# A change to a kernel

A Trainium2 kernel in Tile. Each change is traced through the code before it is run; then its result is given, and at the end why.

## The inputs

From the reference program:

~~~python
D_MODEL = 1024
BATCH = 1
SEQ = 1024
DEPTH = 1
MEM_LEN = 256
MIX_W = 512
N_BRANCH = 3
CONV_K = 3
SB_HEADS = 8
SB_HEAD_DIM = MIX_W // SB_HEADS
SB_BLOCK = 128
RWKV_HEADS = 8
RWKV_HEAD = MIX_W // RWKV_HEADS
DECAY_LORA = 64
ICLR_LORA = 64
GATE_LORA = 128
VRES_LORA = 32
DECAY_SCALE = math.exp(-0.5)
CA_HEADS = 4
CA_HEAD_DIM = D_MODEL // CA_HEADS
FFN_DIM = 2816
FFN_CONV_K = 3
RMS_EPS = 1e-6
GN_EPS = 64e-5
CONV_COLS = 3 * MIX_W
SB_COLS = 3 * MIX_W
GATE_COLS = N_BRANCH * D_MODEL
RWKV_COLS = 3 * MIX_W + DECAY_LORA + ICLR_LORA + GATE_LORA
COMB_COLS = CONV_COLS + SB_COLS + GATE_COLS + RWKV_COLS
OFF_SB = CONV_COLS
OFF_GATE = OFF_SB + SB_COLS
OFF_RWKV = OFF_GATE + GATE_COLS
kernel_name = "hybrid_gated_conv_stickbreak_rwkv7_block"
_drawn_inputs = setup_inputs
def setup_inputs(seed: int = 0) -> dict:
    key = jax.random.key(seed)
    ks = iter(jax.random.split(key, 48))
    def nrm(shape, scale):
        return jax.random.normal(next(ks), shape, jnp.float32) * scale
    def gain(shape):
        return 1.0 + nrm(shape, 0.02)
    L, Lv, D, W, F = DEPTH, DEPTH - 1, D_MODEL, MIX_W, FFN_DIM
    return {
        "x": nrm((BATCH, SEQ, D), 1.0),
        "mem": nrm((BATCH, MEM_LEN, D), 1.0),
        "norm_mix": gain((L, D)),
        "w_comb": nrm((L, D, COMB_COLS), D ** -0.5),
        "conv_w": nrm((L, CONV_K, W), 0.5),
        "mu_rwkv": jax.random.uniform(next(ks), (L, RWKV_COLS), jnp.float32),
        "w0": 0.5 + nrm((L, W), 0.5),
        "w_lora": nrm((L, DECAY_LORA, W), 0.1),
        "a0": nrm((L, W), 0.3),
        "a_lora": nrm((L, ICLR_LORA, W), 0.1),
        "g_lora": nrm((L, GATE_LORA, W), GATE_LORA ** -0.5),
        "k_k": 1.0 + nrm((L, W), 0.1),
        "k_a": 1.0 + nrm((L, W), 0.1),
        "r_k": nrm((L, RWKV_HEADS, RWKV_HEAD), 0.1),
        "lnx_w": gain((L, W)),
        "lnx_b": nrm((L, W), 0.02),
        "w_vres": nrm((Lv, D, VRES_LORA), D ** -0.5),
        "mu_vres": jax.random.uniform(next(ks), (Lv, VRES_LORA), jnp.float32),
        "v0": nrm((Lv, W), 0.3),
        "v_lora": nrm((Lv, VRES_LORA, W), 0.1),
        "branch_proj": nrm((L, N_BRANCH, W, D), W ** -0.5),
        "gate_b": nrm((L, N_BRANCH, D), 0.01),
        "w_mix_out": nrm((L, D, D), D ** -0.5),
        "norm_ca": gain((L, D)),
        "norm_mem": gain((L, D)),
        "ca_wq": nrm((L, D, D), D ** -0.5),
        "ca_wkv": nrm((L, D, 2 * D), D ** -0.5),
        "ca_wo": nrm((L, D, D), D ** -0.5),
        "norm_ffn": gain((L, D)),
        "ffn_up": nrm((L, D, 2 * F), D ** -0.5),
        "ffn_conv_w": nrm((L, FFN_CONV_K, 2 * F), 0.5),
        "ffn_conv_b": nrm((L, 2 * F), 0.02),
        "ffn_down": nrm((L, F, D), F ** -0.5),
        "norm_final": gain((D,)),
    }
def setup_inputs(seed=0):
    import zlib
    import numpy as np
    out = dict(_drawn_inputs(seed))
    spreads = {}
    factors = {'norm_mix': 2.794,
     'k_k': 8.0,
     'lnx_w': 8.0,
     'lnx_b': 8.0,
     'gate_b': 8.0,
     'norm_ca': 8.0,
     'norm_mem': 8.0,
     'norm_ffn': 5.396,
     'ffn_conv_b': 5.024,
     'norm_final': 2.842}
    for name, (base, spread) in spreads.items():
        noise = np.random.default_rng([zlib.crc32(name.encode()), seed]).standard_normal(out[name].shape)
        drawn = base * np.exp(spread * noise) if base else spread * noise
        out[name] = jnp.asarray(drawn.astype(out[name].dtype))
    for name, factor in factors.items():
        out[name] = (out[name] * factor).astype(out[name].dtype)
    return out
~~~

## The kernel

This version passes the check below. Parts that the changes do not touch are left out, as marked.

~~~python
import math
from contextlib import ExitStack
import concourse.bass as bass
import concourse.tile as tile
from concourse import mybir
from concourse.masks import make_identity
F32 = mybir.dt.float32
F32R = mybir.dt.float32r
AF = mybir.ActivationFunctionType
ALU = mybir.AluOpType
PSUM = bass.MemoryType.PSUM
DRAM = bass.MemoryType.DRAM
P = 128
D = 1024
T = 1024
KD = D // P
W = 512
MEM = 256
FF = 2816
NF = FF // P
NT = T // P
# ... lines 22 to 24 left out
OFF_SB = 3 * W
OFF_GATE = 6 * W
OFF_RWKV = OFF_GATE + 3 * D
SEG = 256
NSEG = T // SEG
CH = 64
CPS = SEG // CH
RIGHT = "right"
# ... lines 33 to 41 stand in the diff
POOL_T = ("t1", "t3", "t4")
AHEAD_TILES = 2
GROUPS = (2, 2, 3, 3, 3, 4, 4)
def hybrid_block(tc, A, out):
    nc = tc.nc
    v_, s_, g_, pe = nc.vector, nc.scalar, nc.gpsimd, nc.tensor
    dma = nc.sync.dma_start
    root = ExitStack()
    class Lined:
        def __init__(self, inner):
            self.inner = inner
        def tile(self, shape, dtype, **kw):
            if math.prod(shape[1:]) % LINE:
                kw["padded_shape"] = [shape[0], -(-shape[1] // LINE) * LINE]
            return self.inner.tile(shape, dtype, **kw)
    def pool(stack, name, bufs=1, space=None, side=None):
        kw = dict(name=name, bufs=bufs)
        if side is not None:
            kw["side"] = side
        if space is not None:
            kw["space"] = space
        if space is not DRAM:
            kw["reuse_waits"] = "tile"
        made = stack.enter_context(tc.tile_pool(**kw))
        return Lined(made) if space is None else made
    def f32(ap):
        return ap.bitcast(F32)
    with root:
        edge = root.enter_context(tc.tile_pool(name="edge", bufs=1, side=RIGHT))
        v_.memset(edge.tile([P, EDGE], F32, name="edge"), 0.0)
        const = pool(root, "const")
        pd = pool(root, "pd", 2, PSUM)
        pq = pool(root, "pq", 4, PSUM)
        dram = pool(root, "dram", 1, DRAM)
        def PD():
            return pd.tile([P, 1024], F32, name="pd")
        def PQ():
# ... lines 79 to 84 stand in the diff
        bon_d = dram.tile([P, 4, T], F32, name="bon_d")
        g_d = dram.tile([P, 4, T], F32, name="g_d")
        mk_d = dram.tile([P, 8, MEM], F32, name="mk_d")
        h_d = dram.tile([NT, P, D], F32, name="h_d")
        hid_d = dram.tile([NF, P, T], F32, name="hid_d")
        mv_d = dram.tile([P, 2, D], F32, name="mv_d")
        ident = const.tile([P, P], F32, name="ident")
        make_identity(nc, ident)
        mix = ExitStack()
        mcon = pool(mix, "mconst")
# ... lines 95 to 98 left out
        gm = mcon.tile([P, P], F32, name="gm")
        g_.memset(gm, 1.0)
        for r0 in (0, 64):
# ... lines 102 to 140 left out
        def col(name, j):
            return prm[:, OF[name] + j:OF[name] + j + 1]
# ... lines 143 to 163 left out
        def norm_T(pl, xts, gb, hi, lo, ahead=1, on_pool=()):
            ready = []
            for i in range(len(xts) + ahead):
# ... lines 167 to 182 left out
                for b in range(2):
                    ps = PQ()
                    for j in range(4):
                        pe.transpose(out=ps[:, j * P:(j + 1) * P],
                                     in_=xs[:, (4 * b + j) * P:(4 * b + j + 1) * P],
                                     identity=ident)
# ... lines 189 to 192 left out
        def split_tile(pl, src, shape, lo_e="dve", tag="w", parts=2, rbufs=3):
            lo = pl.tile(shape, F32R, name=tag + "l")
            hi = pl.tile(shape, F32R, name=tag + "h")
            n = shape[1] // parts
            for q in range(parts):
                sl = slice(q * n, (q + 1) * n)
                raw = pl.tile([P, n] + list(shape[2:]), F32, name=tag + "r", bufs=rbufs)
                with tc.high_priority(offset=400):
                    dma(raw, src[:, sl])
                with tc.high_priority(offset=100):
                    s_.copy(hi[:, sl], raw)
                    (v_ if lo_e == "dve" else g_).tensor_tensor(lo[:, sl], raw, f32(hi[:, sl]),
                                                                ALU.subtract)
            return hi, lo
        def dense_fm(ps, wh, wl, xh, xl, nk, kw, half_outer=False):
            def three(k, h):
                o = ps[:, h * 512:(h + 1) * 512]
                pe.matmul(o, wh(k), xh(k, h), start=k == 0, stop=False)
                pe.matmul(o, wh(k), xl(k, h), start=False, stop=False)
                pe.matmul(o, wl(k), xh(k, h), start=False, stop=k == nk - 1)
            if half_outer:
                for h in range(2):
                    for k in range(nk):
                        three(k, h)
            else:
                for k in range(nk):
                    for h in range(2):
                        o = ps[:, h * 512:(h + 1) * 512]
                        pe.matmul(o, wh(k), xh(k, h), start=k == 0, stop=False)
                        pe.matmul(o, wh(k), xl(k, h), start=False, stop=False)
# ... lines 223 to 228 stand in the diff
        xn_lo = xnp.tile([P, KD, T], F32R, name="xn_lo")
        w_comb = A["w_comb"][0].rearrange("(k p) c -> p k c", p=P)
        def proj(pl, c0, half_outer=False, **kw):
            wh, wl = split_tile(pl, w_comb[:, :, c0:c0 + P], [P, KD, P], **kw)
            ps = PD()
            dense_fm(ps, lambda k: wh[:, k, :], lambda k: wl[:, k, :],
                     lambda k, h: xn_hi[:, k, h * 512:(h + 1) * 512],
                     lambda k, h: xn_lo[:, k, h * 512:(h + 1) * 512], KD, None, half_outer)
            return ps
        wf = pool(mix, "wf", 2)
        mst = ExitStack()
        mnp = pool(mst, "memn", side=RIGHT)
        mT = mnp.tile([P, KD, MEM], F32R, name="mT_hi")
        mTl = mnp.tile([P, KD, MEM], F32R, name="mT_lo")
        with ExitStack() as st:
            sp = pool(st, "start")
            xts = [sp.tile([P, D], F32, name="xt", bufs=8) for _ in range(NT)]
# ... lines 246 to 261 left out
        with ExitStack() as st:
            wp = wf
            kp = pool(st, "kp", 1)
# ... lines 265 to 269 left out
            def stacked(r0, tag):
                hi = kp.tile([P, W], F32R, name=tag + "h")
# ... lines 272 to 283 left out
            bmr = kp.tile([P, P], F32R, name="bmr")
# ... lines 285 to 295 left out
            xl = shifted(12, 12, "r", half_outer=True)
# ... lines 297 to 299 left out
            for x, r0 in ((xw, 0), (xa, 64)):
                src = xl[r0:r0 + 64, :]
                s_.copy(x[r0:r0 + 64, :], src)
                v_.tensor_tensor(x[64 - r0:128 - r0, :], src, f32(x[r0:r0 + 64, :]), ALU.subtract)
            xg = shifted(13, 13, "r", half_outer=True)
            s_.activation(xg, xg, AF.Sigmoid)
            xgh = kp.tile([P, T], F32R, name="rkh")
            xgl = kp.tile([P, T], F32R, name="rkl")
            s_.copy(xgh, xg)
            v_.tensor_tensor(xgl, xg, f32(xgh), ALU.subtract)
            def small(use, *terms):
                for h in range(2):
                    tk = slice(h * 512, (h + 1) * 512)
                    ps = PQ()
                    for i, (w, x) in enumerate(terms):
                        pe.matmul(ps, w, x[:, tk], start=i == 0, stop=i == len(terms) - 1)
                    use(tk, ps)
            for p in range(4):
                cs_ = slice(p * P, (p + 1) * P)
                gt = kp.tile([P, T], F32, name="gt", bufs=2)
# ... lines 320 to 325 stand in the diff
                small(lambda t, ps: s_.activation(sg[:, t], ps, AF.Sigmoid, bias=col("w0", p)),
                      (ww[0][:, cs_], xw), (ww[1][:, cs_], xw))
                a = kp.tile([P, T], F32, name="a", bufs=2)
                small(lambda t, ps: s_.activation(a[:, t], ps, AF.Sigmoid, bias=col("a0", p)),
                      (wa[0][:, cs_], xa), (wa[1][:, cs_], xa))
                cs = kp.tile([P, T], F32, name="cs")
                v_.tensor_tensor_scan(cs, rm, sg, 0.0, ALU.mult, ALU.add)
                v_.tensor_tensor(sg, cs, sg, ALU.subtract)
                s_.activation(sg, sg, AF.Exp, scale=-DS)
                Pt = kp.tile([P, T], F32, name="Pt")
                s_.activation(Pt, cs, AF.Exp, scale=-DS)
                s_.activation(cs, cs, AF.Exp, scale=DS)
                v_.tensor_copy(PC[:, p, :], Pt.rearrange("p (c t) -> p c t", t=CH)[:, :, CH - 1])
                AR = kp.tile([P, 16, 2, CH], F32, name="AR")
                BK = kp.tile([P, 16, 2, CH], F32, name="BK")
# ... lines 341 to 346 stand in the diff
                for hf in range(2):
                    ps = PQ()
                    for q in range(4):
                        tt = 4 * hf + q
                        pe.transpose(out=ps[:, q * P:(q + 1) * P], in_=kkr[:, tt * P:(tt + 1) * P],
                                     identity=ident)
                    sq = kp.tile([P, 8, 64], F32, name="sq", bufs=2)
                    s_.activation(sq.rearrange("p a t -> p (a t)"), ps, AF.Square)
                    v_.reduce_sum(out=nv[:, 8 * hf:8 * hf + 8], in_=sq, axis=AX)
                nr = kp.tile([P, 16], F32, name="nr", bufs=2)
                s_.activation(nr, nv, AF.Sqrt)
                v_.tensor_scalar(nr, nr, 1e-30, None, ALU.max)
                ni = kp.tile([P, 16], F32, name="ni", bufs=2)
                v_.reciprocal(ni, nr)
                v_.tensor_tensor(ni, nv, ni, ALU.mult)
                v_.tensor_tensor(nr, nr, ni, ALU.add)
# ... lines 363 to 365 left out
                for hf in range(2):
                    ps = PQ()
                    for q in range(4):
                        tt = 4 * hf + q
                        pe.transpose(out=ps[:, q * P:(q + 1) * P],
                                     in_=bc[:, 2 * tt:2 * tt + 2, :].rearrange("p a b -> p (a b)"),
                                     identity=ident)
# ... lines 373 to 375 left out
                g_.tensor_tensor(kkr, kkr, a, ALU.mult)
                v_.scalar_tensor_tensor(BK[:, :, 0, :], c3(kkr), -1.0, c3(cs), ALU.mult, ALU.mult)
                v_.tensor_scalar(a, a, -1.0, col("k_a", p), ALU.add, ALU.mult)
                v_.scalar_tensor_tensor(k, a, 1.0, k, ALU.add, ALU.mult)
                g_.tensor_tensor(BK[:, :, 1, :], c3(k), c3(cs), ALU.mult)
# ... lines 381 to 383 left out
                g_.tensor_tensor(AR[:, :, 1, :], c3(r), c3(Pt), ALU.mult)
                dma(AR_d[:, :, p].rearrange("s p c x t -> p s (c x t)"),
                    AR.rearrange("p (s c) x t -> p s (c x t)", s=NSEG))
                rk = kp.tile([P, T], F32, name="bc")
                v_.scalar_tensor_tensor(rk, r, col("r_k", p), k, ALU.mult, ALU.mult)
                rkh = kp.tile([P, T], F32R, name="rkh")
                rkl = kp.tile([P, T], F32R, name="rkl")
                s_.copy(rkh, rk)
# ... lines 392 to 422 stand in the diff
            ps = PD()
            o = ps[:, 0:MEM]
            for k in range(KD):
                pe.matmul(o, wh[:, k, :], mT[:, k, :], start=k == 0, stop=False)
                pe.matmul(o, wh[:, k, :], mTl[:, k, :], start=False, stop=False)
                pe.matmul(o, wl[:, k, :], mT[:, k, :], start=False, stop=k == KD - 1)
            t = ftp.tile([P, T], F32, name="ft")
            s_.copy(t[:, 0:MEM], o)
            dma(mk_d[:, c, :], t[:, 0:MEM])
        def mem_v_tile(c):
            cs = slice(D + c * 256, D + (c + 1) * 256)
            w2 = [split_tile(wf, wkv[:, 4 * b:4 * b + 4, cs], [P, 4, 256], lo_e="pool")
                  for b in range(2)]
            ps = PD()
            for m in range(2):
                o = ps[:, m * 256:(m + 1) * 256]
                mc = slice(m * P, (m + 1) * P)
                for k in range(KD):
                    wh, wl = w2[k // 4]
                    pe.matmul(o, mT[:, k, mc], wh[:, k % 4, :], start=k == 0, stop=False)
                    pe.matmul(o, mT[:, k, mc], wl[:, k % 4, :], start=False, stop=False)
                    pe.matmul(o, mTl[:, k, mc], wh[:, k % 4, :], start=False, stop=k == KD - 1)
# ... lines 445 to 459 stand in the diff
            v_.memset(S, 0.0)
            def group_norm(yt, t0):
                tk = slice(t0, t0 + P)
                mn = rp.tile([P, 8], F32, name="mn", bufs=2)
                v_.reduce_sum(out=mn, in_=yt, axis=AX)
                v_.tensor_scalar(mn, mn, 1.0 / 64, None, ALU.mult)
                v_.tensor_tensor(yt, yt, mn[:, :, None].to_broadcast([P, 8, 64]), ALU.subtract)
# ... lines 467 to 470 left out
                v_.tensor_scalar(nv, nv, 1.0 / 64, GN_EPS, ALU.mult, ALU.add)
                nr = rsqrt(rp, nv, 8)
                v_.tensor_tensor(yt, yt, nr[:, :, None].to_broadcast([P, 8, 64]), ALU.mult)
                ps = PQ()
                for pr in range(4):
                    pe.transpose(out=ps[:, pr * P:(pr + 1) * P],
                                 in_=yt[:, 2 * pr:2 * pr + 2, :].rearrange("p a b -> p (a b)"),
                                 identity=ident)
                bon = rp.tile([P, 4, P], F32, name="bon")
                dma(bon, bon_d[:, :, tk])
                gt = rp.tile([P, 4, P], F32, name="gt")
                dma(gt, g_d[:, :, tk])
                z = rp.tile([P, 4, P], F32, name="z")
                for pr in range(4):
                    s_.activation(z[:, pr, :], ps[:, pr * P:(pr + 1) * P], AF.Identity,
                                  scale=col("lnx_w", pr), bias=col("lnx_b", pr))
# ... lines 487 to 489 left out
            def prepare(s):
# ... lines 491 to 498 left out
                for c in range(CPS):
                    for hf in range(2):
                        ps = PQ()
                        for q in range(4):
                            r0, pr = 64 * hf, q
# ... lines 504 to 572 left out
            def chunk(s, c, seg, v3, S, yt):
# ... lines 574 to 597 left out
                X = rp.tile([64, 8, 64], F32, name="X")
# ... lines 599 to 612 left out
                po = PQ()
# ... lines 614 to 619 left out
                r0 = 64 * (c % 2)
# ... lines 621 to 623 left out
            for _ in solve(0, seg, inv):
                pass
            combine(seg, *inv)
            for s in range(NSEG):
                v3 = values(s)
                nxt, inv = None, []
                steps = iter(())
                if s + 1 < NSEG:
                    nxt = prepare(s + 1)
                    steps = solve(s + 1, nxt, inv)
                for c in range(CPS):
                    if c % 2 == 0:
                        yt = rp.tile([P, 8, 64], F32, name="yt", bufs=2)
                    S = chunk(s, c, seg, v3, S, yt)
                    for _ in range(SOLVE_STEPS):
                        next(steps, None)
                    if c % 2 == 1:
                        group_norm(yt, s * SEG + (c - 1) * CH)
# ... lines 642 to 714 stand in the diff
                elif n == 640:
                    cuts = [(0, 384), (384, 640)]
                else:
                    cuts = [(0, 512), (512, n)]
                for c0, c1 in cuts:
                    ps = PQ()
                    o = ps[:, 0:c1 - c0]
                    pe.matmul(o, qh[:, i * P:(i + 1) * P], ks[:, c0:c1], start=True, stop=False)
                    pe.matmul(o, ql[:, i * P:(i + 1) * P], ks[:, c0:c1], start=False, stop=True)
                    e = min(c1, n)
                    s_.activation(Z[:, c0:e], ps[:, 0:e - c0], AF.Sigmoid)
                    s_.activation(B[:, c0:e], ps[:, 0:e - c0], AF.Sigmoid, scale=-1.0)
                if i % 2 == 0:
                    g_.memset(Z[:, n:n + P], 0.0)
                for t, fv in ((Z, 0.0), (B, 1.0)):
                    g_.affine_select(out=t[:, n - P:n], in_=t[:, n - P:n],
                                     compare_op=ALU.is_gt, fill=fv, base=0,
                                     pattern=[[-1, P]], channel_multiplier=1)
                v_.tensor_tensor_scan(B[:, 0:n][:, ::-1], B[:, 0:n][:, ::-1],
# ... lines 734 to 741 stand in the diff
                        for i2 in range(2):
                            pe.transpose(out=ps[:, j2 * 256 + i2 * P:j2 * 256 + i2 * P + P],
                                         in_=Zs[i2][:, j * P:(j + 1) * P], identity=ident)
                    ah = sp.tile([P, 512], F32R, name="ah", bufs=3)
# ... lines 746 to 751 stand in the diff
                        sl = slice(j2 * 256, j2 * 256 + 256)
# ... lines 753 to 758 stand in the diff
                v_.tensor_tensor(yo[a0:a0 + 64, m * 256:(m + 1) * 256],
                                 po[a0:a0 + 64, 0:256], tp[a0:a0 + 64], ALU.add)
# ... lines 761 to 770 stand in the diff
                        Zs = []
# ... lines 772 to 805 stand in the diff
            for i in order:
                ps = PD()
                tk = slice(i * P, (i + 1) * P)
                for k in range(n):
                    (ah, al), (wh, wl) = acts[k], ws[k]
                    for c in range(2):
                        cs = slice(c * 512, (c + 1) * 512)
                        pe.matmul(ps[:, cs], ah[:, tk], wh[:, cs], start=k == 0, stop=False)
                        pe.matmul(ps[:, cs], ah[:, tk], wl[:, cs], start=False, stop=False)
                    for c in range(2):
                        cs = slice(c * 512, (c + 1) * 512)
                        pe.matmul(ps[:, cs], al[:, tk], wh[:, cs], start=False, stop=k == n - 1)
                if add:
                    v_.tensor_tensor(h[i], ps, h[i], ALU.add)
                else:
                    with tc.high_priority(offset=600):
# ... lines 822 to 843 stand in the diff
                v_.tensor_tensor(ml, gt, f32(mh), ALU.subtract)
                return mh, ml
            acts = [merged(0), merged(1)]
            for j in range(0, KD, 2):
                if j + 2 < KD:
                    acts += [merged(j + 2), merged(j + 3)]
                accumulate(wp, acts[:2], [A["w_mix_out"][0, k * P:(k + 1) * P, :]
                                          for k in (j, j + 1)])
                acts = acts[2:]
        mrg.close()
        mix.close()
        with ExitStack() as st:
            wp = pool(st, "wc", 2)
            s3 = ExitStack()
            hnp = pool(s3, "hn", side=RIGHT)
            hh = hnp.tile([P, KD, T], F32R, name="hn_hi")
            hl = hnp.tile([P, KD, T], F32R, name="hn_lo")
# ... lines 861 to 870 left out
            def q_proj(hd):
                q = []
                for dt in range(2):
                    c = 2 * hd + dt
                    wh, wl = split_tile(wp, wq[:, :, c * P:(c + 1) * P], [P, KD, P], rbufs=1)
# ... lines 876 to 880 left out
                    qh = ap.tile([P, T], F32R, name="qh")
                    ql = ap.tile([P, T], F32R, name="ql")
# ... lines 883 to 886 left out
            def attend(hd, q):
# ... lines 888 to 905 left out
                def softmax(i2):
                    ps = PQ()
                    e = cp.tile([P, 512], F32, name="e", bufs=2)
                    for x in range(2):
                        tk = slice((2 * i2 + x) * P, (2 * i2 + x + 1) * P)
                        oo = ps[:, x * 256:(x + 1) * 256]
                        for dt in range(2):
                            qh, ql = q[dt]
# ... lines 914 to 920 left out
                    for x in range(2):
                        sl = slice(x * 256, (x + 1) * 256)
                        s_.activation(e[:, sl], ps[:, sl], AF.Exp, scale=1.0 / 16,
                                      bias=mx[:, x:x + 1], accum_out=sm[:, x:x + 1])
# ... lines 925 to 929 left out
                def turn(i2, e, pT):
                    ps = PQ()
                    for m in range(2):
                        for x in range(2):
                            pe.transpose(out=ps[:, m * 256 + x * P:m * 256 + (x + 1) * P],
                                         in_=e[:, x * 256 + m * P:x * 256 + (m + 1) * P],
                                         identity=ident)
                    p3 = ps.rearrange("p (m t) -> p m t", m=2)
                    sl = slice(i2 * 256, (i2 + 1) * 256)
                    s_.copy(pT[0][:, :, sl], p3)
                    v_.tensor_tensor(pT[1][:, :, sl], p3, f32(pT[0][:, :, sl]), ALU.subtract)
# ... lines 941 to 953 left out
                for i2 in range(4):
                    if i2 % 2 == 0:
                        pT = [cp.tile([P, 2, 512], F32R, name=f"pT{x}") for x in range(2)]
                    nxt = softmax(i2 + 1) if i2 < 3 else None
# ... lines 958 to 973 left out
            X = {n: [xc.tile([P, 4, 512], F32R, name=f"{n}{x}") for x in range(2)]
# ... lines 975 to 983 left out
            def put(n, src, q):
                hi, lo = (x[:, :, q * P:(q + 1) * P] for x in X[n])
# ... lines 986 to 989 left out
            def operands(i):
                with tc.high_priority(offset=100):
                    xs = normed(i)
                for b in range(2):
                    ps = PQ()
                    for j in range(4):
                        pe.transpose(out=ps[:, j * P:(j + 1) * P],
                                     in_=xs[:, (4 * b + j) * P:(4 * b + j + 1) * P],
                                     identity=ident)
# ... lines 999 to 1018 left out
            wpt = [wp.tile([P, 2, 4, P], F32R, name="wp", bufs=10)]
# ... lines 1020 to 1030 left out
                t = wpt.pop() if wpt else wp.tile([P, 2, 4, P], F32R, name="wp", bufs=10)
# ... lines 1032 to 1147 left out
~~~

## The check

Each version is built for the chip and then run in the instruction-level simulator with its race detector on. The run must end, and the outputs must be finite and agree with the reference within bounds. A version can fail by a data race, a semaphore race, a deadlock, NaN or inf, wrong values, a read of memory that it has not written, or a refusal by the build. The simulator fills memory that was never written with NaN and refuses most reads of bytes that still belong to an earlier tile. Tile gives a tile its slot at its first write; tiles of one tag take their slots in the order in which the code first writes them, while other ready work may be reordered; a deadlock over slots is found when the kernel is built. The race detector takes semaphore waits and drains, with what follows from them, as order. Queue order serves between TensorE's matmuls and transposes, except in the row-tile case below; on another engine it does not order a compute instruction's write after an earlier compute instruction's read, whatever the distance. It also counts as data races, when nothing orders them, two engines on one PSUM bank and 32-partition quadrant, reads included; two matmuls from different row tiles of one tiling mode into one bank and quadrant; and two Pool instructions in which different Q7 cores both read or both write the same 16 partitions, the cores being counted from each operand's start partition. A wait on an engine's compute instruction covers its earlier compute instructions. Most reads of SBUF or PSUM bytes last written under another tensor's name are refused, padding included.

## Change 1, to the kernel above

~~~diff
--- before.py
+++ after.py
@@ -33,9 +33,8 @@
 LINE = 64
 EDGE = 24
 AX = mybir.AxisListType.X
-FILL = "gm" * 12 + "g" * 12 + "cccc"
-FILL_R = 24
-FILL_S = 5
+FILL = "gm" * 12
+FILL_S = ("pcpgpcgg", "pcpgpcgg", "pgpgpggg")
 SOLVE_STEPS = 11
 MERGE = (0, 2, 1)
 POOL_X = (4, 5, 6, 7)
@@ -79,6 +78,7 @@
             return pq.tile([P, 512], F32, name="pq")
         gate_d = dram.tile([3, KD, P, T], F32, name="gate_d")
         y_d = dram.tile([3, P, 4, T], F32, name="y_d")
+        acc_d = dram.tile([2, KD, P, T], F32, name="acc_d")
         AR_d = dram.tile([NSEG, P, 4, CPS, 2, CH], F32, name="AR_d")
         BK_d = dram.tile([NSEG, P, 4, CPS, 2, CH], F32, name="BK_d")
         v_d = dram.tile([P, 4, T], F32, name="v_d")
@@ -223,6 +223,22 @@
                     for h in range(2):
                         o = ps[:, h * 512:(h + 1) * 512]
                         pe.matmul(o, wl(k), xh(k, h), start=False, stop=k == nk - 1)
+        def run_all(steps):
+            while True:
+                try:
+                    next(steps)
+                except StopIteration as end:
+                    return end.value
+        def dense_steps(ps, wh, wl, xh, xl, nk):
+            for k in range(nk):
+                for h in range(2):
+                    o = ps[:, h * 512:(h + 1) * 512]
+                    pe.matmul(o, wh(k), xh(k, h), start=k == 0, stop=False)
+                    pe.matmul(o, wh(k), xl(k, h), start=False, stop=False)
+                for h in range(2):
+                    o = ps[:, h * 512:(h + 1) * 512]
+                    pe.matmul(o, wl(k), xh(k, h), start=False, stop=k == nk - 1)
+                yield k
         xst = ExitStack()
         xnp = pool(xst, "xn", side=RIGHT)
         xn_hi = xnp.tile([P, KD, T], F32R, name="xn_hi")
@@ -320,6 +336,7 @@
                 small(lambda t, ps: s_.copy(gt[:, t], ps),
                       (gwh[:, cs_], xgh), (gwh[:, cs_], xgl), (gwl[:, cs_], xgh))
                 dma(g_d[:, p, :], gt)
+            bonus = []
             for p in range(4):
                 cs_ = slice(p * P, (p + 1) * P)
                 sg = kp.tile([P, T], F32, name="sg")
@@ -341,6 +358,8 @@
                 def c3(t):
                     return t.rearrange("p (c t) -> p c t", t=CH)
                 k = shifted(4 + p, 4 + p, "k")
+                if bonus:
+                    bonus.pop()()
                 kkr = kp.tile([P, T], F32, name="kkr")
                 s_.activation(kkr, k, AF.Identity, scale=col("k_k", p))
                 nv = kp.tile([P, 16], F32, name="nv", bufs=2)
@@ -392,31 +411,80 @@
                 v_.tensor_tensor(rkl, rk, f32(rkh), ALU.subtract)
                 vv = shifted(8 + p, 8 + p, "v")
                 dma(v_d[:, p, :], vv)
-                bon = kp.tile([P, T], F32, name="gt", bufs=2)
-                small(lambda t, ps: v_.tensor_tensor(bon[:, t], ps, vv[:, t], ALU.mult),
-                      (bmr, rkh), (bmr, rkl))
-                dma(bon_d[:, p, :], bon)
+                def add_bonus(p=p, rkh=rkh, rkl=rkl, vv=vv):
+                    bon = kp.tile([P, T], F32, name="gt", bufs=2)
+                    small(lambda t, ps: v_.tensor_tensor(bon[:, t], ps, vv[:, t], ALU.mult),
+                          (bmr, rkh), (bmr, rkl))
+                    dma(bon_d[:, p, :], bon)
+                bonus.append(add_bonus)
+            bonus.pop()()
         ftp = pool(mix, "ft", 2)
-        def conv_tile(j):
-            ps = proj(wf, W + j * P, lo_e="pool")
-            u = ftp.tile([P, T], F32, name="ft")
-            s_.copy(u, ps)
-            ps = proj(wf, 2 * W + j * P, lo_e="pool")
-            v_.tensor_tensor(u, ps, u, ALU.mult)
-            t = ftp.tile([P, T], F32, name="ft")
-            s_.activation(t, u, AF.Identity, scale=col("conv_w", 8 + j))
-            v_.scalar_tensor_tensor(t[:, 1:T], u[:, 0:T - 1], col("conv_w", 4 + j), t[:, 1:T],
-                                    ALU.mult, ALU.add)
-            v_.scalar_tensor_tensor(t[:, 2:T], u[:, 0:T - 2], col("conv_w", j), t[:, 2:T],
-                                    ALU.mult, ALU.add)
-            ps = proj(wf, j * P, lo_e="pool")
-            v_.tensor_tensor(t, ps, t, ALU.mult)
-            dma(y_d[0][:, j, :], t)
+        def conv_jobs(j):
+            own = {}
+            def first(ps):
+                own["u"] = ftp.tile([P, T], F32, name="ft")
+                s_.copy(own["u"], ps)
+            def second(ps):
+                u = own["u"]
+                v_.tensor_tensor(u, ps, u, ALU.mult)
+                t = own["t"] = ftp.tile([P, T], F32, name="ft")
+                s_.activation(t, u, AF.Identity, scale=col("conv_w", 8 + j))
+                v_.scalar_tensor_tensor(t[:, 1:T], u[:, 0:T - 1], col("conv_w", 4 + j), t[:, 1:T],
+                                        ALU.mult, ALU.add)
+                v_.scalar_tensor_tensor(t[:, 2:T], u[:, 0:T - 2], col("conv_w", j), t[:, 2:T],
+                                        ALU.mult, ALU.add)
+            def third(ps):
+                v_.tensor_tensor(own["t"], ps, own["t"], ALU.mult)
+                dma(y_d[0][:, j, :], own["t"])
+            return [(W + j * P, first), (2 * W + j * P, second), (j * P, third)]
+        def gate_job(n, j):
+            def use(ps):
+                t = ftp.tile([P, T], F32, name="ft")
+                s_.activation(t, ps, AF.Sigmoid, bias=col("gate_b", n * KD + j))
+                dma(gate_d[n, j], t)
+            return OFF_GATE + n * D + j * P, use
         def gate_tile(n, j):
-            ps = proj(wf, OFF_GATE + n * D + j * P, lo_e="pool")
-            t = ftp.tile([P, T], F32, name="ft")
-            s_.activation(t, ps, AF.Sigmoid, bias=col("gate_b", n * KD + j))
-            dma(gate_d[n, j], t)
+            c0, use = gate_job(n, j)
+            use(proj(wf, c0, lo_e="pool"))
+        def proj_run(job):
+            c0, use = job
+            def load():
+                return split_tile(wf, w_comb[:, :, c0:c0 + P], [P, KD, P], lo_e="pool")
+            def run(w):
+                ps = PD()
+                yield from dense_steps(ps, lambda k: w[0][:, k, :], lambda k: w[1][:, k, :],
+                                       lambda k, h: xn_hi[:, k, h * 512:(h + 1) * 512],
+                                       lambda k, h: xn_lo[:, k, h * 512:(h + 1) * 512], KD)
+                use(ps)
+            return load, run, KD
+        class Stream:
+            def __init__(self, jobs, yields):
+                self.jobs = list(jobs)
+                self.rate = sum(n for _, _, n in jobs) / yields
+                self.due = 0.0
+                self.now = None
+                self.next = self.jobs[0][0]()
+            def step(self):
+                while True:
+                    if self.now is None:
+                        if not self.jobs:
+                            return False
+                        w = self.next
+                        run = self.jobs.pop(0)[1]
+                        if self.jobs:
+                            self.next = self.jobs[0][0]()
+                        self.now = run(w)
+                    if next(self.now, "end") != "end":
+                        return True
+                    self.now = None
+            def beside(self, work):
+                for _ in work:
+                    self.due += self.rate
+                    while self.due >= 1:
+                        self.due -= 1
+                        self.step()
+                while self.step():
+                    pass
         wkv = A["ca_wkv"][0].rearrange("(k p) c -> p k c", p=P)
         def mem_k_tile(c):
             wh, wl = split_tile(wf, wkv[:, :, c * P:(c + 1) * P], [P, KD, P], lo_e="pool")
@@ -445,15 +513,10 @@
             t = ftp.tile([P, T], F32, name="ft")
             s_.copy(t[:, 0:512], ps[:, 0:512])
             dma(mv_d[:, :, c * 256:(c + 1) * 256], t[:, 0:512].rearrange("p (m c) -> p m c", m=2))
-        gates = [(lambda n=n, j=j: gate_tile(n, j)) for n in range(3) for j in range(KD)]
+        gates = [(n, j) for n in range(3) for j in range(KD)]
+        convs = [job for j in range(4) for job in conv_jobs(j)]
         mems = ([(lambda c=c: mem_k_tile(c)) for c in range(8)]
                 + [(lambda c=c: mem_v_tile(c)) for c in range(4)])
-        convs = [(lambda j=j: conv_tile(j)) for j in range(4)]
-        fillers = {"g": gates, "m": mems, "c": convs}
-        fillers = [fillers[o].pop(0) for o in FILL]
-        def fill(n):
-            for _ in range(min(n, len(fillers))):
-                fillers.pop(0)()
         with ExitStack() as st:
             rp = pool(st, "rp", 1)
             S = rp.tile([P, 4, P], F32, name="S", bufs=2)
@@ -642,73 +705,80 @@
                 if nxt is not None:
                     combine(nxt, *inv)
                 seg = nxt
-        fill(FILL_R)
+        for o in FILL:
+            if o == "g":
+                gate_tile(*gates.pop(0))
+            else:
+                mems.pop(0)()
         mst.close()
         with ExitStack() as st:
-            wp = wf
             sp = pool(st, "sb", 1)
             s0 = ExitStack()
             sps = [pool(s0, "sb0", 1), sp]
-            bw = {}
-            def branch_y(yp, rpool, tag, n):
-                yh = yp.tile([P, 4, T], F32R, name="yh")
-                yl = yp.tile([P, 4, T], F32R, name="yl")
+            def branch_y(yh, yl, rpool, tag, n):
                 for k in range(4):
                     yr = rpool.tile([P, T], F32, name=tag)
                     dma(yr, y_d[n][:, k, :])
-                    s_.copy(yh[:, k, :], yr)
-                    v_.tensor_tensor(yl[:, k, :], yr, f32(yh[:, k, :]), ALU.subtract)
-                return yh, yl
-            def branch(n, j, y, wpool, rpool, tag):
-                if j % 2 == 0:
-                    bp = A["branch_proj"][0, n].rearrange("(k p) c -> p k c", p=P)
-                    bw[n] = split_tile(wpool, bp[:, :, j * P:(j + 2) * P], [P, 4, 2 * P])
-                wh, wl = bw[n]
+                    s_.copy(yh[k], yr)
+                    v_.tensor_tensor(yl[k], yr, f32(yh[k]), ALU.subtract)
+            def y_tiles(yp):
+                yh = yp.tile([P, 4, T], F32R, name="yh")
+                yl = yp.tile([P, 4, T], F32R, name="yl")
+                return [yh[:, k, :] for k in range(4)], [yl[:, k, :] for k in range(4)]
+            def branch_w(n, j, wpool):
+                bp = A["branch_proj"][0, n].rearrange("(k p) c -> p k c", p=P)
+                return split_tile(wpool, bp[:, :, j * P:(j + 2) * P], [P, 4, 2 * P])
+            def branch_steps(n, j, w, y, rpool, tag):
                 gt = rpool.tile([P, T], F32, name=tag)
                 dma(gt, gate_d[n, j])
                 ps = PD()
                 c0 = (j % 2) * P
-                dense_fm(ps, lambda k: wh[:, k, c0:c0 + P], lambda k: wl[:, k, c0:c0 + P],
-                         lambda k, f: y[0][:, k, f * 512:(f + 1) * 512],
-                         lambda k, f: y[1][:, k, f * 512:(f + 1) * 512], 4, None)
+                yield from dense_steps(ps, lambda k: w[0][:, k, c0:c0 + P],
+                                       lambda k: w[1][:, k, c0:c0 + P],
+                                       lambda k, f: y[0][k][:, f * 512:(f + 1) * 512],
+                                       lambda k, f: y[1][k][:, f * 512:(f + 1) * 512], 4)
                 return ps, gt
-            def sb_proj(p):
+            def sb_jobs(p, out):
                 pp = sps[p % 2]
-                ps = proj(wp, OFF_SB + 1024 + p * P)
-                vf = sp.tile([P, T], F32, name="vf")
-                s_.copy(vf, ps)
-                vt = pp.tile([P, 8, 2, 2, 64], F32R, name="vt")
-                for b in range(2):
-                    ps = PQ()
-                    for j in range(4):
-                        pe.transpose(out=ps[:, j * P:(j + 1) * P],
-                                     in_=vf[:, (4 * b + j) * P:(4 * b + j + 1) * P],
-                                     identity=ident)
-                    p4 = ps.rearrange("p (j h d) -> p j h d", j=4, h=2)
-                    hi = vt[:, 4 * b:4 * b + 4, :, 0, :]
-                    s_.copy(hi, p4)
-                    v_.tensor_tensor(vt[:, 4 * b:4 * b + 4, :, 1, :], p4, f32(hi), ALU.subtract)
-                ps = proj(wp, OFF_SB + 512 + p * P)
-                ks, qh, ql = [], [], []
-                for h in range(2):
-                    a0, b0 = 64 * h, 64 - 64 * h
-                    t = pp.tile([P, T], F32R, name="ks", bufs=2)
-                    s_.copy(t[a0:a0 + 64], ps[a0:a0 + 64])
-                    v_.tensor_tensor(t[b0:b0 + 64], ps[a0:a0 + 64], f32(t[a0:a0 + 64]),
-                                     ALU.subtract)
-                    ks.append(t)
-                ps = proj(wp, OFF_SB + p * P)
-                for h in range(2):
-                    a0, b0 = 64 * h, 64 - 64 * h
-                    t = pp.tile([P, T], F32R, name="qh", bufs=2)
-                    u = pp.tile([P, T], F32R, name="ql", bufs=2)
-                    for r0 in (0, 64):
-                        s_.activation(t[r0:r0 + 64], ps[a0:a0 + 64], AF.Copy, scale=0.125)
-                        v_.scalar_tensor_tensor(u[r0:r0 + 64], ps[a0:a0 + 64], 0.125,
-                                                f32(t[r0:r0 + 64]), ALU.mult, ALU.subtract)
-                    qh.append(t)
-                    ql.append(u)
-                return vt, ks, qh, ql
+                def use_v(ps):
+                    vf = sp.tile([P, T], F32, name="vf")
+                    s_.copy(vf, ps)
+                    vt = pp.tile([P, 8, 2, 2, 64], F32R, name="vt")
+                    for b in range(2):
+                        ps = PQ()
+                        for j in range(4):
+                            pe.transpose(out=ps[:, j * P:(j + 1) * P],
+                                         in_=vf[:, (4 * b + j) * P:(4 * b + j + 1) * P],
+                                         identity=ident)
+                        p4 = ps.rearrange("p (j h d) -> p j h d", j=4, h=2)
+                        hi = vt[:, 4 * b:4 * b + 4, :, 0, :]
+                        s_.copy(hi, p4)
+                        v_.tensor_tensor(vt[:, 4 * b:4 * b + 4, :, 1, :], p4, f32(hi),
+                                         ALU.subtract)
+                    out["vt"] = vt
+                def use_k(ps):
+                    out["ks"] = []
+                    for h in range(2):
+                        a0, b0 = 64 * h, 64 - 64 * h
+                        t = pp.tile([P, T], F32R, name="ks", bufs=2)
+                        s_.copy(t[a0:a0 + 64], ps[a0:a0 + 64])
+                        v_.tensor_tensor(t[b0:b0 + 64], ps[a0:a0 + 64], f32(t[a0:a0 + 64]),
+                                         ALU.subtract)
+                        out["ks"].append(t)
+                def use_q(ps):
+                    out["qh"], out["ql"] = [], []
+                    for h in range(2):
+                        a0 = 64 * h
+                        t = pp.tile([P, T], F32R, name="qh", bufs=2)
+                        u = pp.tile([P, T], F32R, name="ql", bufs=2)
+                        for r0 in (0, 64):
+                            s_.activation(t[r0:r0 + 64], ps[a0:a0 + 64], AF.Copy, scale=0.125)
+                            v_.scalar_tensor_tensor(u[r0:r0 + 64], ps[a0:a0 + 64], 0.125,
+                                                    f32(t[r0:r0 + 64]), ALU.mult, ALU.subtract)
+                        out["qh"].append(t)
+                        out["ql"].append(u)
+                return [(OFF_SB + 1024 + p * P, use_v), (OFF_SB + 512 + p * P, use_k),
+                        (OFF_SB + p * P, use_q)]
             def scores(i, n, Z, B, qh, ql, ks):
                 if n <= 512:
                     cuts = [(0, max(n, 256))]
@@ -734,8 +804,7 @@
                                       B[:, 0:1].to_broadcast([P, n]), 1.0, ALU.mult, ALU.bypass)
                 v_.tensor_tensor(Z[:, 0:n - 1], Z[:, 0:n - 1], B[:, 1:n], ALU.mult)
             def weighted(p, h, m, Zs, vt, yo):
-                po = PQ()
-                for jj in range(m + 1):
+                def turn(jj):
                     ps = PQ()
                     for j2 in range(2):
                         j = 2 * jj + j2
@@ -746,6 +815,13 @@
                     al = sp.tile([P, 512], F32R, name="al", bufs=3)
                     s_.copy(ah, ps)
                     v_.tensor_tensor(al, ps, f32(ah), ALU.subtract)
+                    return ah, al
+                cur = turn(0)
+                yield
+                po = PQ()
+                for jj in range(m + 1):
+                    nxt = turn(jj + 1) if jj < m else None
+                    ah, al = cur
                     for j2 in range(2):
                         j = 2 * jj + j2
                         lv = vt[:, j, h].rearrange("p x d -> p (x d)")
@@ -753,6 +829,9 @@
                         pe.matmul(po[:, 0:256], lv, ah[:, sl], start=j == 0, stop=False)
                         pe.matmul(po[:, 0:256], lv, al[:, sl], start=False,
                                   stop=j == 2 * m + 1)
+                    if nxt is not None:
+                        yield
+                    cur = nxt
                 a0, b0 = 64 * h, 64 - 64 * h
                 tp = sp.tile([P, 256], F32, name="tp", bufs=2)
                 s_.copy(tp[a0:a0 + 64], po[b0:b0 + 64, 0:256])
@@ -761,10 +840,7 @@
                 if h == 1 and m == 3:
                     dma(y_d[1][:, p, :], yo)
             late = []
-            def flush(keep=0):
-                while len(late) > keep:
-                    weighted(*late.pop(0))
-            def sb_att(p, vt, ks, qh, ql):
+            def sb_att(p, d):
                 yo = sp.tile([P, T], F32, name="yo", bufs=1)
                 for h in range(2):
                     for m in range(4):
@@ -772,34 +848,53 @@
                         for i in (2 * m, 2 * m + 1):
                             Z = sp.tile([P, T], F32, name="Z", bufs=4)
                             B = sp.tile([P, T], F32, name="B", bufs=2)
-                            scores(i, P * (i + 1), Z, B, qh[h], ql[h], ks[h])
+                            scores(i, P * (i + 1), Z, B, d["qh"][h], d["ql"][h], d["ks"][h])
                             Zs.append(Z)
-                        late.append((p, h, m, Zs, vt, yo))
-                        flush(1)
-            cur = sb_proj(0)
+                            yield
+                        if late:
+                            yield from weighted(*late.pop())
+                        late.append((p, h, m, Zs, d["vt"], yo))
+                if p == 3:
+                    yield from weighted(*late.pop())
+            YIELDS = 2 * 8 + 2 * 10
+            cur = {}
+            Stream([proj_run(job) for job in sb_jobs(0, cur)], 1).beside(())
             for p in range(3):
-                sb_att(p, *cur)
-                if p == 2:
-                    flush()
-                    s0.close()
-                cur = sb_proj(p + 1)
-                fill(FILL_S)
-            fill(len(fillers))
+                after = {}
+                ahead = sb_jobs(p + 1, after)
+                jobs = []
+                for o in FILL_S[p]:
+                    if o == "p":
+                        jobs.append(ahead.pop(0))
+                    elif o == "g":
+                        jobs.append(gate_job(*gates.pop(0)))
+                    else:
+                        jobs += [convs.pop(0) for _ in range(3)]
+                Stream([proj_run(job) for job in jobs], YIELDS).beside(sb_att(p, cur))
+                cur = after
             xst.close()
-            hp = pool(root, "h", side=RIGHT)
-            h = [hp.tile([P, D], F32, name=f"h{i}") for i in range(NT)]
-            for i in range(NT):
-                dma(h[i], A["x"][0, i * P:(i + 1) * P, :])
-            sb_att(3, *cur)
-            flush()
-            mrg = ExitStack()
-            accp = pool(mrg, "mac", side=RIGHT)
-            acc = [accp.tile([P, T], F32, name=f"acc{j}") for j in range(KD)]
-            yp = pool(mrg, "my", side=RIGHT)
-            y = branch_y(yp, ftp, "ft", MERGE[0])
-            for j in range(KD):
-                ps, gt = branch(MERGE[0], j, y, wf, ftp, "ft")
-                v_.tensor_tensor(acc[j], ps, gt, ALU.mult)
+            s0.close()
+            m0 = ExitStack()
+            y2 = y_tiles(pool(m0, "my2", side=RIGHT))
+            y0 = y_tiles(pool(m0, "my0", side=RIGHT))
+            mt = pool(m0, "mt", 6, side=RIGHT)
+            branch_y(*y0, mt, "mt", MERGE[0])
+            branch_y(*y2, mt, "mt", MERGE[1])
+            def merge_run(x, j):
+                n, y = MERGE[x], (y0, y2)[x]
+                def run(w):
+                    for jj in (j, j + 1):
+                        ps, gt = yield from branch_steps(n, jj, w, y, mt, "mt")
+                        v_.tensor_tensor(gt, ps, gt, ALU.mult)
+                        dma(acc_d[x, jj], gt)
+                return lambda: branch_w(n, j, wf), run, 8
+            Stream([merge_run(x, j) for x in range(2) for j in range(0, KD, 2)],
+                   YIELDS + 5).beside(sb_att(3, cur))
+            m0.close()
+        hp = pool(root, "h", side=RIGHT)
+        h = [hp.tile([P, D], F32, name=f"h{i}") for i in range(NT)]
+        for i in range(NT):
+            dma(h[i], A["x"][0, i * P:(i + 1) * P, :])
         def accumulate(wp, acts, wrows, after=None, rbufs=3, add=True, order=range(NT)):
             ws = [split_tile(wp, r, [P, D], rbufs=rbufs) for r in wrows] if wp else wrows
             n = len(acts)
@@ -822,22 +917,26 @@
                         s_.copy(h[i], ps)
                 if after is not None:
                     after(i)
-        mp = pool(mix, "mg", 4)
+        mp = pool(mix, "mg", 6)
+        mrg = ExitStack()
+        yp = pool(mrg, "my", side=RIGHT)
         wp = pool(mrg, "wm", 3, side=RIGHT)
-        with ExitStack() as st:
-            y = branch_y(pool(st, "my2"), mp, "gt", MERGE[1])
-            for j in range(KD):
-                ps, gt = branch(MERGE[1], j, y, wf, mp, "gt")
-                v_.tensor_tensor(gt, ps, gt, ALU.mult)
-                g_.tensor_tensor(acc[j], acc[j], gt, ALU.add)
         with ExitStack() as st:
             ap = pool(st, "ma", 4)
             n = MERGE[2]
-            y = branch_y(yp, mp, "gt", n)
+            y = y_tiles(yp)
+            branch_y(*y, mp, "gt", n)
+            bw = {}
             def merged(j):
-                ps, gt = branch(n, j, y, wp, mp, "gt")
+                if j % 2 == 0:
+                    bw[0] = branch_w(n, j, wp)
+                a0, a1 = (mp.tile([P, T], F32, name="gt") for _ in range(2))
+                dma(a0, acc_d[0, j])
+                dma(a1, acc_d[1, j])
+                g_.tensor_tensor(a0, a0, a1, ALU.add)
+                ps, gt = run_all(branch_steps(n, j, bw[0], y, mp, "gt"))
                 v_.tensor_tensor(gt, ps, gt, ALU.mult)
-                v_.tensor_tensor(gt, acc[j], gt, ALU.add)
+                v_.tensor_tensor(gt, a0, gt, ALU.add)
                 mh = ap.tile([P, T], F32R, name="mh")
                 ml = ap.tile([P, T], F32R, name="ml")
                 s_.copy(mh, gt)
~~~

### Trace

1. Diff, in order.
 - FILL becomes "gm" * 12. FILL_S becomes three 8-character strings, and FILL_R goes.
 - DRAM tile `acc_d` [2, KD, P, T] is added.
 - `run_all` and `dense_steps` are generators of matmuls over both halves of a PD tile.
 - The bonus (tags rkh, rkl, gt; one PQ per half) is delayed by one p.
 - `conv_tile` becomes `conv_jobs`. `gate_tile` is split into `gate_job` plus a projection. `proj_run` and `Stream` are added (tags wh/wl/wr, PD).
 - `gates` and `convs` become plain lists, and `fillers` and `fill` go.
 - `branch_y`, `branch_steps` and `sb_jobs` replace their forerunners. `weighted` yields between turns (PQ, ah, al).
 - `flush` goes, and `s0.close()` moves after the loop over p.
 - Merge operands move to right-side pools my2, my0 and mt. Partial products go through `acc_d`. Pool mg has 6 bufs.

2. `dense_steps`: for k=0, h=0 the hi*hi matmul has start=True, then hi*lo. h=1 does the same in the other bank, and then lo*hi runs in both. For k=3 nothing starts. For k=nk-1 the last lo*hi has stop=True. Each 512-column fp32 half is a whole 2 KiB bank, so no second start clears an open group. Other tiles may be interleaved between yields, but they occupy their own banks. The arithmetic equals that of `dense_fm`.

3. Delayed bonus. Does rkh get overwritten before `add_bonus` reads it? Tag rkh has one slot. For p=0 it is written, and `bonus.pop()()` for p=1 runs after shifted k and before the new rkh. For p=3 the final pop follows the loop. Arguments are bound as defaults, so p, rkh, rkl and vv are the right ones. `gt` was last used by the g_d loop and by earlier bonuses. The slot order of "v" lies in the unprinted `shifted`, but the old vv is read before the next shifted v is written. Closed on the printed lines.

4. `Stream` weights. The constructor loads job 0. The first step takes w, loads job 1, then runs job 0, so two wh/wl pairs are live and wf has 2 bufs. Job 2 is loaded only after every matmul of job 0 has been emitted. Its first write waits only for readers that precede it in the code, so no cycle arises here.

5. Conv jobs. Each "c" pops three. FILL_S[0] holds two c's, FILL_S[1] two and FILL_S[2] none: 4 * 3 = 12 = 4 tiles * 3 jobs. "ft" has 2 bufs, and within a conv first, second and third are adjacent, so u and t live together and no gate job falls between them. All four columns of `y_d[0]` are written. The count closes.

6. Gate jobs, counted the same way. Who writes each `gate_d[n, j]`? The list has 3 * 8 = 24 pairs, n outer.
 - "gm" * 12 pops 12: (0,0) to (0,7) and (1,0) to (1,3).
 - "pcpgpcgg" holds p,c,p,g,p,c,g,g, so 3 g's: (1,4), (1,5), (1,6).
 - The second equal string takes (1,7), (2,0), (2,1).
 - "pgpgpggg" holds p,g,p,g,p,g,g,g, so 5 g's: (2,2) to (2,6).
 - Total: 12 + 3 + 3 + 5 = 23. (2,7) stays in the list.

 The removed code had 12 + 12 = 24 g's and ended with `fill(len(fillers))`. The new code prints no drain of `gates` after the p loop. The unprinted lines are unchanged from a version whose `gates` was already emptied by the 24 pops, so they cannot be the ones taking the last pair.

7. Is (2,7) read? `MERGE = (0, 2, 1)`, so x=1 has n=2. The stream list contains `merge_run(1, 6)`, whose loop `for jj in (j, j + 1)` reaches jj=7. `branch_steps(2, 7, ...)` issues `dma(gt, gate_d[n, j])` on `gate_d[2, 7]`, 128 by 1024 fp32 values. No write to them exists. The DRAM tile has other parts written, so ordering has nothing to wait for, and the bytes are the never-written fill. `v_.tensor_tensor(gt, ps, gt, ALU.mult)` would then carry it to `acc_d[1, 7]` and `merged(7)`. The read happens on every schedule.

8. vt slots. Can vt(2) cycle with vt(0)? Both are in sps[0] with one buf. In sb_att(1) the stream has 12 * 8 = 96 steps over 36 yields, about 2.67 each, so the ninth step falls after the fourth yield and `use_v` for p=2 is emitted there. The late `weighted(0, 1, 3)` has then done only jj=0, and its jj=1..3 matmuls still read vt(0). The vt(2) copy must wait for them. Meanwhile PQ holds two transposes of vf and `po`, leaving one of 4 slots for turn(2) and then turn(3), whose copies do not need vt(2). Those turns can finish and release vt(0), provided other ready work passes the blocked copy. No cycle is forced.

9. `s0.close()`. The old lines did `flush()` before closing at p == 2. In the new ones sb_att(2) leaves `late` = (2, 1, 3, ...) with its vt in pool sb0 (2 % 2 = 0). `s0.close()` follows, then sb_att(3) calls `weighted` on it and reads vt. The new right pools take 32 + 32 + 24 = 88 KiB where xn held 64 KiB, so mt may reach sb0's old bytes. Whether releases wait for accesses traced after the close is not settled by the printed lines. If they do, mt's first write waits harmlessly. If not, vt is read as another tile's bytes. This is a possible fault, of the same kind as step 7.

10. Merge tail. `acc_d[0, j]` and `acc_d[1, j]` are written by DMA for all j=0..7 and read back in `merged`, which Tile tracks on the tile. The Pool add has a0 and a1 in SBUF, which is legal. In `merged` the gt tag holds a0, a1 and the gate, at most 3 of 6 slots. Closed, save for the content of `acc_d[1, 7]`.

11. Weighing. Step 7 is certain on every schedule: `gate_d[2, 7]` is read and nothing writes it. Step 9 is possible and of the same class. Step 8 forces no build failure. NaN in the output would follow from the unwritten read, which is met first. The forecast is a read of never-written memory.

Verdict before the run: it reads memory that it has not written, or goes out of bounds (chance of passing: 3 in 100).

### Result

The version produced NaN or inf.

~~~text
NonfiniteError: gate_d_71 has 131072 nan elements, 100%
~~~

## Trying a fix

Steps 6 and 7 found this fault. The message's `gate_d_71` is the tile `gate_d`; its 131072 nan elements are one 128 by 1024 block, the size of `gate_d[2, 7]`. A 24th gate is needed; adding it to `FILL` leaves every `Stream` rate unchanged.

~~~diff
--- before.py
+++ after.py
@@ -34,5 +34,5 @@
 EDGE = 24
 AX = mybir.AxisListType.X
-FILL = "gm" * 12
+FILL = "gm" * 12 + "g"
 FILL_S = ("pcpgpcgg", "pcpgpcgg", "pgpgpggg")
 SOLVE_STEPS = 11
~~~

`FILL` now pops 13 gates and the three strings 3, 3 and 5, so all 24 pairs are written before the merge reads them. The mems stay at 12 and the convs at 12 jobs. The added `gate_tile` reuses the slots of wf, ft and PD, so no space is added. Step 9 should close too, since a first write waits for the last use of earlier tiles on its bytes. A race hidden behind the NaN remains the main risk. Chance of passing: 86 in 100.

The patched version passed the check.

The run confirms that the added letter `g` suffices for this check; the patched version was not run on a chip. The patch cures the fault: the missing projection and sigmoid are really computed, and no order is added for its own sake. The three streams still carry eleven gates, as in the change. The pass also bears out the forecast about step 9.

## Why change 1 failed

The deciding rule is the check's own: the simulator fills memory that was never written with NaN, so a slice of an fp32 DRAM tile that no write reaches, like `gate_d[2, 7]`, brings NaN to its reader. Before the change, the old `FILL` string held a letter for every gate, and `fill(len(fillers))` emptied whatever was left.

A chip would be harmed too (not run): the code never computes that gate, so leftover DRAM bytes would multiply the last column block of branch 2.

The trace in hindsight. The cause was found, and steps 6 and 7 decided it. The forecast named a read of never-written memory, and the check reported the NaN that such a read meets. One description is false, without effect on the forecast: step 1 calls `run_all` a generator of matmuls, but it has no `yield`; it drives a generator with `next(steps)` to its end and returns `end.value`. Step 7's onward path to `acc_d[1, 7]` and `merged(7)` is not shown by the run; the message stops at `gate_d_71`. Step 3 says "Closed on the printed lines", yet the slot of `vv` rests on the unprinted `shifted`. Step 9 left open a point that is settled: of overlapping tiles, a first write waits for the last use of the tiles written earlier on its bytes, so the early `s0.close()` does not expose vt. The patched version keeps the delayed bonus, the slot waits of step 8 and that early close. A deadlock over slots is found when the kernel is built, so its pass bears out step 8, and this check reported no fault of the other two.

To carry over. When a work list is drained by letters in constant strings and nothing afterwards takes what they leave, count the letters against the list's length and follow the last item to its reader.
